# A change to a kernel

A Trainium2 kernel in Tile. Each change is traced through the code before it is run; then its result is given, and at the end why.

## The reference

~~~python
import jax, jax.numpy as jnp
from jax import lax
import numpy as np
D_MODEL = 1024
BATCH = 1
SEQ = 512
DEPTH = 2
GRID_W = 64
NA_WIN_ROWS = 8
NA_WIN_COLS = 16
NA_HEADS = 16
NA_HEAD_DIM = D_MODEL // NA_HEADS
MLA_HEADS = 16
MLA_Q_RANK = 384
MLA_KV_RANK = 256
MLA_NOPE = 64
MLA_ROPE = 32
MLA_V = 64
ROPE_BASE = 10000.0
Q_BLOCK = 128
PLE_DIM = 256
EPS = 1e-6
N_MIXERS = 2
N_A = (DEPTH + 1) // 2
N_B = DEPTH // 2
kernel_name = "hybrid_natten_mla_encoder"
def rmsnorm(x, g):
    xf = x.astype(jnp.float32)
    y = xf * lax.rsqrt(jnp.mean(xf * xf, axis=-1, keepdims=True) + EPS)
    return (y * g.astype(jnp.float32)).astype(x.dtype)
def rope_tables(seq, dim):
    inv = 1.0 / (ROPE_BASE ** (jnp.arange(0, dim, 2, dtype=jnp.float32) / dim))
    ang = jnp.arange(seq, dtype=jnp.float32)[:, None] * inv[None, :]
    return jnp.cos(ang), jnp.sin(ang)
def apply_rope(x, cos, sin):
    x1, x2 = jnp.split(x, 2, axis=-1)
    c = cos[None, :, None, :].astype(x.dtype)
    s = sin[None, :, None, :].astype(x.dtype)
    return jnp.concatenate([x1 * c - x2 * s, x1 * s + x2 * c], axis=-1)
def neighbourhood_attention(q, k, v, rpb):
    B, S, H, dh = q.shape
    rows = S // GRID_W
    kr = min(NA_WIN_ROWS, rows)
    kc = NA_WIN_COLS
    qg = q.reshape(B, rows, GRID_W, H, dh)
    kg = k.reshape(B, rows, GRID_W, H, dh)
    vg = v.reshape(B, rows, GRID_W, H, dh)
    cols = jnp.arange(GRID_W)
    col_start = jnp.clip(cols - kc // 2, 0, GRID_W - kc)
    col_idx = col_start[:, None] + jnp.arange(kc)[None, :]
    col_off = col_idx - cols[:, None] + (NA_WIN_COLS - 1)
    scale = dh ** -0.5
    def row_block(r):
        rs = jnp.clip(r - kr // 2, 0, rows - kr)
        q_r = lax.dynamic_index_in_dim(qg, r, axis=1, keepdims=False)
        k_band = lax.dynamic_slice_in_dim(kg, rs, kr, axis=1)
        v_band = lax.dynamic_slice_in_dim(vg, rs, kr, axis=1)
        k_win = k_band[:, :, col_idx]
        v_win = v_band[:, :, col_idx]
        row_off = rs + jnp.arange(kr) - r + (NA_WIN_ROWS - 1)
        bias = rpb[:, row_off[:, None, None], col_off[None, :, :]]
        bias = bias.transpose(0, 2, 1, 3).astype(jnp.float32)
        s = jnp.einsum('bwhd,biwjhd->bhwij', q_r, k_win).astype(jnp.float32) * scale
        s = (s + bias[None]).reshape(B, H, GRID_W, kr * kc)
        pr = jax.nn.softmax(s, axis=-1).reshape(B, H, GRID_W, kr, kc).astype(v.dtype)
        return jnp.einsum('bhwij,biwjhd->bwhd', pr, v_win)
    o = lax.map(row_block, jnp.arange(rows))
    return o.transpose(1, 0, 2, 3, 4).reshape(B, S, H, dh)
def block_attention(q, k, v):
    B, S, H, dqk = q.shape
    nb = S // Q_BLOCK
    qb = q.reshape(B, nb, Q_BLOCK, H, dqk).transpose(1, 0, 2, 3, 4)
    scale = dqk ** -0.5
    def one(qblk):
        s = jnp.einsum('bqhd,bkhd->bhqk', qblk, k).astype(jnp.float32) * scale
        pr = jax.nn.softmax(s, axis=-1).astype(v.dtype)
        return jnp.einsum('bhqk,bkhd->bqhd', pr, v)
    o = lax.map(one, qb)
    return o.transpose(1, 0, 2, 3, 4).reshape(B, S, H, v.shape[-1])
def mixer_na(xn, w_in, rpb, w_out):
    B, S, _ = xn.shape
    hd = NA_HEADS * NA_HEAD_DIM
    q, k, v, z = jnp.split(xn @ w_in, 4, axis=-1)
    shp = (B, S, NA_HEADS, NA_HEAD_DIM)
    o = neighbourhood_attention(q.reshape(shp), k.reshape(shp), v.reshape(shp), rpb)
    return (o.reshape(B, S, hd) * jax.nn.silu(z)) @ w_out
def mixer_mla(xn, w_in, q_norm, w_qb, kv_norm, w_kvb, w_out):
    B, S, _ = xn.shape
    H = MLA_HEADS
    c_q, c_kv, k_rope, z = jnp.split(
        xn @ w_in, [MLA_Q_RANK, MLA_Q_RANK + MLA_KV_RANK, MLA_Q_RANK + MLA_KV_RANK + MLA_ROPE], axis=-1)
    cos, sin = rope_tables(S, MLA_ROPE)
    q = (rmsnorm(c_q, q_norm) @ w_qb).reshape(B, S, H, MLA_NOPE + MLA_ROPE)
    q_nope, q_pe = jnp.split(q, [MLA_NOPE], axis=-1)
    q_pe = apply_rope(q_pe, cos, sin)
    kv = (rmsnorm(c_kv, kv_norm) @ w_kvb).reshape(B, S, H, MLA_NOPE + MLA_V)
    k_nope, v = jnp.split(kv, [MLA_NOPE], axis=-1)
    k_pe = apply_rope(k_rope[:, :, None, :], cos, sin)
    k = jnp.concatenate([k_nope, jnp.broadcast_to(k_pe, (B, S, H, MLA_ROPE))], axis=-1)
    q = jnp.concatenate([q_nope, q_pe], axis=-1)
    o = block_attention(q, k, v)
    return (o.reshape(B, S, H * MLA_V) * jax.nn.silu(z)) @ w_out
def setup_inputs(seed: int = 0) -> dict:
    key = jax.random.key(seed)
    ks = jax.random.split(key, 20)
    f32 = jnp.float32
    def w(k, shape, fan_in):
        return jax.random.normal(k, shape, f32) * fan_in ** -0.5
    def gain(k, shape):
        return 1.0 + 0.05 * jax.random.normal(k, shape, f32)
    na_in = 4 * NA_HEADS * NA_HEAD_DIM
    mla_in = MLA_Q_RANK + MLA_KV_RANK + MLA_ROPE + MLA_HEADS * MLA_V
    return {
        "x": jax.random.normal(ks[0], (BATCH, SEQ, D_MODEL), f32),
        "p": jax.random.normal(ks[1], (DEPTH, BATCH, SEQ, PLE_DIM), f32),
        "norm_g": gain(ks[2], (DEPTH, D_MODEL)),
        "na_w_in": w(ks[3], (N_A, D_MODEL, na_in), D_MODEL),
        "na_rpb": 0.1 * jax.random.normal(ks[4], (N_A, NA_HEADS, 2 * NA_WIN_ROWS - 1, 2 * NA_WIN_COLS - 1), f32),
        "na_w_out": w(ks[5], (N_A, NA_HEADS * NA_HEAD_DIM, D_MODEL), NA_HEADS * NA_HEAD_DIM),
        "mla_w_in": w(ks[6], (N_B, D_MODEL, mla_in), D_MODEL),
        "mla_q_norm": gain(ks[7], (N_B, MLA_Q_RANK)),
        "mla_w_qb": w(ks[8], (N_B, MLA_Q_RANK, MLA_HEADS * (MLA_NOPE + MLA_ROPE)), MLA_Q_RANK),
        "mla_kv_norm": gain(ks[9], (N_B, MLA_KV_RANK)),
        "mla_w_kvb": w(ks[10], (N_B, MLA_KV_RANK, MLA_HEADS * (MLA_NOPE + MLA_V)), MLA_KV_RANK),
        "mla_w_out": w(ks[11], (N_B, MLA_HEADS * MLA_V, D_MODEL), MLA_HEADS * MLA_V),
        "ple_norm": gain(ks[12], (DEPTH, D_MODEL)),
        "ple_w_gate": w(ks[13], (DEPTH, D_MODEL, D_MODEL), D_MODEL),
        "ple_w_proj": w(ks[14], (DEPTH, PLE_DIM, D_MODEL), PLE_DIM),
        "final_norm": gain(ks[15], (D_MODEL,)),
    }
def reference(x, p, norm_g, na_w_in, na_rpb, na_w_out, mla_w_in, mla_q_norm, mla_w_qb,
              mla_kv_norm, mla_w_kvb, mla_w_out, ple_norm, ple_w_gate, ple_w_proj, final_norm):
    for i in range(DEPTH):
        xn = rmsnorm(x, norm_g[i])
        j = i // N_MIXERS
        if i % N_MIXERS == 0:
            y = mixer_na(xn, na_w_in[j], na_rpb[j], na_w_out[j])
        else:
            y = mixer_mla(xn, mla_w_in[j], mla_q_norm[j], mla_w_qb[j],
                          mla_kv_norm[j], mla_w_kvb[j], mla_w_out[j])
        h = x + y
        gate = jax.nn.sigmoid(rmsnorm(h, ple_norm[i]) @ ple_w_gate[i])
        x = h + gate * (p[i] @ ple_w_proj[i])
    return rmsnorm(x, final_norm)
_drawn_inputs = setup_inputs
def setup_inputs(seed=0):
    import zlib
    import numpy as np
    out = dict(_drawn_inputs(seed))
    spreads = {}
    factors = {'norm_g': 6.554, 'na_rpb': 8.0, 'mla_q_norm': 8.0, 'mla_kv_norm': 8.0, 'ple_norm': 99.981}
    for name, (base, spread) in spreads.items():
        noise = np.random.default_rng([zlib.crc32(name.encode()), seed]).standard_normal(out[name].shape)
        drawn = base * np.exp(spread * noise) if base else spread * noise
        out[name] = __import__('jax').numpy.asarray(drawn.astype(out[name].dtype))
    for name, factor in factors.items():
        out[name] = (out[name] * factor).astype(out[name].dtype)
    return out
~~~

## The kernel

This version passes the check below. Parts that the changes do not touch are left out, as marked.

~~~python
from contextlib import ExitStack
import concourse.bass as bass
import concourse.tile as tile
from concourse import mybir
F32 = mybir.dt.float32
F32R = mybir.dt.float32r
AF = mybir.ActivationFunctionType
ALU = mybir.AluOpType
AX = mybir.AxisListType
PSUM = bass.MemoryType.PSUM
P = 128
S = 512
D = 1024
NT = S // P
KD = D // P
H = 16
EPS = 1e-6
NEG = -3.0e38
QSC = 96.0 ** -0.5
def win(t, r0, r1, off, dims):
    b = t[r0:r1]
    return bass.AP(tensor=b.tensor, offset=b.offset + off, ap=[list(b.ap[0])] + [list(d) for d in dims])
class Trunk:
    def __init__(self, tc, ctx, a, dbg=None):
        self.tc, self.nc, self.a = tc, tc.nc, a
        self.dbg = dbg or {}
        nc = self.nc
        ec = ctx.enter_context
        self.const = ec(tc.tile_pool(name="const", bufs=1))
        self.big = ec(tc.tile_pool(name="big", bufs=8))
        self.zp = ec(tc.tile_pool(name="zp", bufs=8))
        self.wp = ec(tc.tile_pool(name="wp", bufs=4))
        self.ps = ec(tc.tile_pool(name="ps", bufs=2, space=PSUM))
        self.ident = self.const.tile([P, P], F32, name="ident")
        nc.sync.dma_start(self.ident, a["ident"])
# ... lines 36 to 42 stand in the diff
        t = self.ps.tile([P, S], F32, name="ps_" + tag, tag=tag)
# ... lines 44 to 52 stand in the diff
        hi = pool.tile([P, 1024], F32R, name="whi", tag="whi", bufs=self.wxn if extra else 3)
        lo = pool.tile([P, 1024], F32R, name="wlo", tag="wlo", bufs=self.wxn if extra else 3)
        nc.scalar.activation(hi[:, :n], raw[:, :n], AF.Copy)
        nc.gpsimd.tensor_tensor(out=lo[:, :n], in0=raw[:, :n], in1=hi[:, :n].bitcast(F32), op=ALU.subtract)
        return hi, lo
    def split(self, hi, lo, src, scale=1.0):
        nc = self.nc
        nc.scalar.activation(hi, src, AF.Copy, scale=scale)
        if scale == 1.0:
            nc.vector.tensor_tensor(out=lo, in0=src, in1=hi.bitcast(F32), op=ALU.subtract)
        else:
            nc.vector.scalar_tensor_tensor(lo, src, scale, hi.bitcast(F32), op0=ALU.mult, op1=ALU.subtract)
    def move(self, dst, src):
        self.nc.sync.dma_start(dst.bitcast(F32), src.bitcast(F32))
    def mms(self, out, terms):
        nc = self.nc
        n = len(terms)
        for i, (l, r) in enumerate(terms):
            last = nc.tensor.matmul(out, l, r, start=i == 0, stop=i == n - 1)
        return last
    def rms(self, dst, src, g, n):
        nc = self.nc
        ss = self.small.tile([P, 1], F32, name="ss", tag="ss")
        rs = self.small.tile([P, 1], F32, name="rs", tag="rs")
        nc.scalar.activation(dst, src, AF.Square, accum_out=ss)
        nc.vector.tensor_scalar(ss, ss, 1.0 / n, EPS, op0=ALU.mult, op1=ALU.add)
        nc.gpsimd.tensor_tensor(out=rs, in0=ss, in1=self.half, op=ALU.pow)
        nc.vector.scalar_tensor_tensor(dst, src, rs, g, op0=ALU.mult, op1=ALU.mult)
    def bcast(self, pool, ap, n, name, tag=None, bufs=None):
        t = pool.tile([P, n], F32, name=name, tag=tag or name, bufs=bufs or 1)
        self.nc.sync.dma_start(t, bass.AP(tensor=ap.tensor, offset=ap.offset, ap=[[0, P], [1, n]]))
        return t
    def transposes(self, blocks):
        t = self.psum("T")
        for i, b in enumerate(blocks):
            self.nc.tensor.transpose(t[:, i * P:(i + 1) * P], b, self.ident)
        return t
    def rows_to_cols(self, xn, dst):
        for g in range(2):
            t = self.transposes([xn[:, (4 * g + i) * P:(4 * g + i + 1) * P] for i in range(4)])
            hi, lo = dst(g)
            self.split(hi, lo, t.rearrange("p (a b) -> p a b", a=4))
    def proj_T(self, out, w, xT):
        whi, wlo = w
        xh, xl = xT
        t = []
        W = lambda a, k: a[:, k * P:(k + 1) * P]
        X = lambda a, k: a[k // 4][:, k % 4, :]
        t += [(W(whi, k), X(xh, k)) for k in range(KD)]
        t += [(W(whi, k), X(xl, k)) for k in range(KD)]
        t += [(W(wlo, k), X(xh, k)) for k in range(KD)]
        return self.mms(out, t)
    def z_phase(self, wap, xT):
        zs = []
        for j in range(8):
            w = self.load_w(wap[j], 1024)
            ps = self.psum("mm")
            self.proj_T(ps, w, xT)
            z = self.zp.tile([P, S], F32, name="z", tag="z")
            self.nc.scalar.activation(z, ps, AF.Silu)
            zs.append(z)
        return zs
    def finish_pair(self, pool, OA, OB, z, oT, j):
# ... lines 116 to 118 left out
        nc.scalar.activation(tmp[0:64], OA[64:128], AF.Copy)
        nc.vector.tensor_tensor(out=u[0:64], in0=OA[0:64], in1=tmp[0:64], op=ALU.add)
        nc.scalar.activation(tmp[64:128], OB[0:64], AF.Copy)
        nc.vector.tensor_tensor(out=u[64:128], in0=OB[64:128], in1=tmp[64:128], op=ALU.add)
        nc.gpsimd.tensor_tensor(out=u, in0=u, in1=z, op=ALU.mult)
        hi = oT[0][j // 4][:, j % 4, :]
        lo = oT[1][j // 4][:, j % 4, :]
        nc.scalar.activation(hi, u, AF.Copy)
        nc.gpsimd.tensor_tensor(out=lo, in0=u, in1=hi.bitcast(F32), op=ALU.subtract)
# ... lines 128 to 132 left out
    def na_heads(self, pool, xT, zs, oT):
# ... lines 134 to 137 left out
        def project(j):
            if j % 2 == 0:
                g = j // 2
                wv = [self.load_w(a["na_v"][g, c], 1024) for c in range(2)]
                vts = V[g] = []
                for kt in range(4):
                    ps = self.psum("mm")
                    W = lambda s, k: wv[k // 4][s][:, (k % 4) * 256:(k % 4 + 1) * 256]
                    t = [(X(xh, k, kt), W(0, k)) for k in range(KD)]
                    t += [(X(xl, k, kt), W(0, k)) for k in range(KD)]
                    t += [(X(xh, k, kt), W(1, k)) for k in range(KD)]
                    self.mms(ps[:, :256], t)
                    vt = pool.tile([P, S], F32R, name="vt", tag="vt", bufs=8)
                    self.v_split(vt, ps[:, :256])
                    vts.append(vt)
            wq = self.load_w(a["na_qk"][j], 1024)
            psq = self.psum("mm")
# ... lines 155 to 157 left out
            nc.scalar.activation(sa[0:64], psq[0:64], AF.Copy, scale=0.125)
            nc.scalar.activation(sb[64:128], psq[64:128], AF.Copy, scale=0.125)
            nc.vector.scalar_tensor_tensor(sa[64:128], psq[0:64], 0.125, sa[0:64].bitcast(F32),
                                           op0=ALU.mult, op1=ALU.subtract)
            nc.vector.scalar_tensor_tensor(sb[0:64], psq[64:128], 0.125, sb[64:128].bitcast(F32),
                                           op0=ALU.mult, op1=ALU.subtract)
            s0 = []
            for s in (sa, sb):
# ... lines 166 to 168 left out
                s0.append(e0)
            wk = self.load_w(a["na_qk"][8 + j], 1024)
            psk = self.psum("mm")
            last = self.proj_T(psk, wk, xT)
# ... lines 173 to 175 left out
            nc.scalar.activation(da[0:64], psk[0:64], AF.Copy)
            nc.scalar.activation(da[64:128], psk[0:64], AF.Copy)
            nc.scalar.activation(db[64:128], psk[64:128], AF.Copy)
            nc.scalar.activation(db[0:64], psk[64:128], AF.Copy)
            nc.vector.tensor_tensor(out=kl[0:64], in0=psk[0:64], in1=da[0:64].bitcast(F32), op=ALU.subtract)
            nc.vector.tensor_tensor(out=kl[64:128], in0=psk[64:128], in1=db[64:128].bitcast(F32), op=ALU.subtract)
            A[j] = (sa, sb), s0, (da, db), kl
            return last
        def attend(j):
            sq, s0, dk, kl = A.pop(j)
            O = []
            for e in range(2):
                c = (2 * j + e) % 4 * P
                O.append(self.na_head(pool, 2 * j + e, sq[e], s0[e], dk[e], kl, 64 * e,
                                      [vt[:, c:c + P] for vt in V[j // 2]]))
            self.finish_pair(pool, O[0], O[1], zs[j], oT, j)
        last = project(0)
        for j in range(8):
            if j < 7:
                last = project(j + 1)
            attend(j)
        return last.ins
    def na_head(self, pool, h, sq, s0, dk, kl, r0, vh):
# ... lines 199 to 201 left out
        ex = pool.tile([P, 896], F32, name="ex", tag="ex", bufs=2)
# ... lines 203 to 206 left out
        for half in range(2):
            sp = self.psum("S")
# ... lines 209 to 220 left out
            for i in range(2):
                qt = 2 * half + i
                c = slice(qt, qt + 1)
                if qt == 0:
                    for r, sc in ((slice(0, 64), slice(0, 128)), (slice(64, 128), slice(128, 256))):
                        nc.vector.tensor_tensor_reduce(out=ex[r, 0:P], in0=sp[r, sc], in1=bias[r, 0:P], scale=1.0,
                                                       scalar=NEG, op0=ALU.add, op1=ALU.max, accum_out=mx[r, c])
                else:
                    nc.vector.tensor_tensor_reduce(out=ex[:, ecol(qt)], in0=sp[:, i * 256:(i + 1) * 256],
                                                   in1=bias[:, P:], scale=1.0, scalar=NEG, op0=ALU.add, op1=ALU.max,
                                                   accum_out=mx[:, c])
            hs = slice(2 * half, 2 * half + 2)
            nc.vector.tensor_scalar(mx[:, hs], mx[:, hs], -1.0, None, op0=ALU.mult)
            for i in range(2):
                qt = 2 * half + i
                e = ex[:, ecol(qt)]
                nc.scalar.activation(e, e, AF.Exp, bias=mx[:, qt:qt + 1], accum_out=sm[:, qt:qt + 1])
            nc.vector.reciprocal(rc[:, hs], sm[:, hs])
            for i in range(2):
                qt = 2 * half + i
                e = ex[:, ecol(qt)]
                nc.gpsimd.tensor_tensor(out=e, in0=e, in1=rc[:, qt:qt + 1].to_broadcast([P, e.shape[1]]), op=ALU.mult)
        pts = []
        E = lambda qt, s: ex[:, 256 * qt - 128 + s * P:256 * qt + s * P]
        for blocks in ([(0, ex[0:64, 0:P]), (64, E(1, 0)), (192, E(1, 1)), (320, E(2, 0))],
                       [(0, E(2, 1)), (128, E(3, 0)), (256, E(3, 1)), (384, ex[64:128, 0:P])]):
            t = self.psum("T")
            for c, b in blocks:
                r = b.shape[0]
                i = self.ident[64:128, 64:128] if c == 384 else self.ident[0:r, 0:r]
                nc.tensor.transpose(t[:, c:c + r], b, i)
            ph = pool.tile([P, S], F32R, name="ph", tag="pt", bufs=8)
            pl = pool.tile([P, S], F32R, name="pl", tag="pt", bufs=8)
            self.split(ph[:, :448], pl[:, :448], t[:, :448])
            pts.append((ph, pl))
        O = self.psum("O")
        n = 0
        for kt, o, g, c in ((0, 0, 0, 0), (2, 192, 1, 0), (1, 64, 0, 192), (3, 320, 1, 256)):
            w = 192 if kt in (0, 3) else 256
            for s in pts[g]:
                nc.tensor.matmul(O[:, o:o + w], vh[kt], s[:, c:c + w], start=n == 0, stop=n == 7,
                                 skip_group_check=True)
                n += 1
        return O
    @staticmethod
    def by_chunk(L, W):
        m = []
        for c in range(4):
            for s, r in ((0, 0), (1, 0), (0, 1)):
                m += [(L(s, k), W(r, k)) for k in (2 * c, 2 * c + 1)]
        return m
# ... lines 272 to 278 stand in the diff
                W = lambda s, k: ws[k // 2][s][:, (k % 2) * S:(k % 2 + 1) * S]
                m = self.by_chunk(L, W)
                with self.tc.issue_after(last_mm):
                    self.mms(ps, m)
                r = res[t][:, n * S:(n + 1) * S]
# ... lines 284 to 316 stand in the diff
                    after(t)
    def mla_c(self, pool, xT, cT, sets):
        nc, a = self.nc, self.a
        tok = pool.tile([P, NT, 2, 16], F32, name="tok", tag="tok", bufs=1)
        nc.sync.dma_start(tok, a["rope_tok"])
        gq = self.bcast(pool, a["q_norm"], 384, "gq")
        gkv = self.bcast(pool, a["kv_norm"], 256, "gkv")
        cs = [pool.tile([P, 672], F32, name=f"c{t}", tag="c", bufs=4) for t in range(NT)]
# ... lines 325 to 331 stand in the diff
                self.mms(ps[:, :wn], self.by_chunk(lambda s, k: L(xT[s], k, t), W))
                nc.scalar.activation(cs[t][:, w0:w0 + wn], ps[:, :wn], AF.Copy)
        slab_h = pool.tile([P, S], F32R, name="slab_h", tag="slab", bufs=2)
        slab_l = pool.tile([P, S], F32R, name="slab_l", tag="slab", bufs=2)
        for t in range(NT):
            c = cs[t]
            cn = pool.tile([P, 768], F32, name="cn", tag="cn", bufs=1)
            self.rms(cn[:, 0:384], c[:, 0:384], gq, 384)
            self.rms(cn[:, 384:640], c[:, 384:640], gkv, 256)
            cos, sin = tok[:, t, 0, :], tok[:, t, 1, :]
            x1, x2 = c[:, 640:656], c[:, 656:672]
            tp = pool.tile([P, 64], F32, name="tp", tag="tp", bufs=2)
            nc.vector.memset(cn[:, 640:672], 0.0)
            nc.vector.memset(cn[:, 736:768], 0.0)
            nc.vector.tensor_tensor(out=tp[:, 0:16], in0=x1, in1=cos, op=ALU.mult)
            nc.vector.tensor_tensor(out=tp[:, 16:32], in0=x2, in1=sin, op=ALU.mult)
            nc.vector.tensor_tensor(out=tp[:, 32:48], in0=x1, in1=sin, op=ALU.mult)
            nc.vector.tensor_tensor(out=tp[:, 48:64], in0=x2, in1=cos, op=ALU.mult)
            for b in (672, 704):
                nc.vector.tensor_tensor(out=cn[:, b:b + 16], in0=tp[:, 0:16], in1=tp[:, 16:32], op=ALU.subtract)
                nc.vector.tensor_tensor(out=cn[:, b + 16:b + 32], in0=tp[:, 32:48], in1=tp[:, 48:64], op=ALU.add)
            t1 = self.transposes([cn[:, i * P:(i + 1) * P] for i in range(4)])
            self.split(cT[0][:, 0:4, t * P:(t + 1) * P], cT[1][:, 0:4, t * P:(t + 1) * P],
                       t1.rearrange("p (a b) -> p a b", a=4))
            t2 = self.transposes([cn[:, i * P:(i + 1) * P] for i in range(4, 6)])
            self.split(cT[0][:, 4, t * P:(t + 1) * P], cT[1][:, 4, t * P:(t + 1) * P], t2[:, 0:P])
            self.split(slab_h[:, t * P:(t + 1) * P], slab_l[:, t * P:(t + 1) * P], t2[:, P:2 * P])
        for st in sets:
            for s, sl in enumerate((slab_h, slab_l)):
                self.move(st["ke"][s][64:96], sl[64:96])
                self.move(st["ko"][s][0:64], sl[0:64])
                self.move(st["qo"][s][0:32], sl[0:32])
    def mla_heads(self, pool, cT, sets, zs, oT):
        nc, a = self.nc, self.a
        rc_t = pool.tile([P, S], F32, name="rope_c", tag="rope_c", bufs=1)
        rs_t = pool.tile([P, S], F32, name="rope_s", tag="rope_s", bufs=1)
        nc.sync.dma_start(rc_t, a["rope_c"])
        nc.sync.dma_start(rs_t, a["rope_s"])
        swap = [(i + 16) % 32 for i in range(32)]
        ch, cl = cT
        def qproj(out, w, o):
            W = lambda s, k: w[s][:, o + k * P:o + (k + 1) * P]
            self.mms(out, [(W(0, k), ch[:, k, :]) for k in range(3)] + [(W(0, k), cl[:, k, :]) for k in range(3)]
                     + [(W(1, k), ch[:, k, :]) for k in range(3)])
        def kproj(out, w, o):
            W = lambda s, k: w[s][:, o + k * P:o + (k + 1) * P]
            return self.mms(out, [(W(0, k), ch[:, 3 + k, :]) for k in range(2)]
                            + [(W(0, k), cl[:, 3 + k, :]) for k in range(2)]
                            + [(W(1, k), ch[:, 3 + k, :]) for k in range(2)])
        R, V, W_, A = {}, {}, {}, {}
        def group(g):
            wr = self.load_w(a["mla_qr"][g], 384)
            psr = self.psum("mm")
            qproj(psr, wr, 0)
            xr = pool.tile([P, S], F32, name="xr", tag="ex", bufs=4)
            sw = pool.tile([P, S], F32, name="sw", tag="ex", bufs=4)
            nc.scalar.activation(xr, psr, AF.Copy)
            nc.vector.stream_shuffle(sw, xr, swap)
            nc.vector.tensor_tensor(out=xr, in0=psr, in1=rc_t, op=ALU.mult)
            nc.gpsimd.tensor_tensor(out=sw, in0=sw, in1=rs_t, op=ALU.mult)
# ... lines 392 to 394 left out
            nc.scalar.activation(rh, xr, AF.Copy)
            nc.gpsimd.tensor_tensor(out=rl, in0=xr, in1=rh.bitcast(F32), op=ALU.subtract)
            R[g] = rh, rl
            wkv = self.load_w(a["mla_kv"][g], 1024)
            vts = []
            for t in range(NT):
                ps = self.psum("mm")
                L = lambda s, k: cT[s][:, 3 + k, t * P:(t + 1) * P]
                W = lambda s, k: wkv[s][:, 512 + k * 256:512 + (k + 1) * 256]
                self.mms(ps[:, :256], [(L(0, k), W(0, k)) for k in range(2)] + [(L(1, k), W(0, k)) for k in range(2)]
                         + [(L(0, k), W(1, k)) for k in range(2)])
                vt = pool.tile([P, S], F32R, name="vt", tag="vt", bufs=8)
                self.v_split(vt, ps[:, :256])
                vts.append(vt)
            V[g] = vts
            W_[g] = wkv, self.load_w(a["mla_qn"][g], 768)
        def project(j):
            g, jj = j // 2, j % 2
            wkv, wn = W_[g]
            rh, rl = R[g]
            st = sets[j % 2]
            qe, qo, ke, ko = st["qe"], st["qo"], st["ke"], st["ko"]
            psq = self.psum("mm")
            qproj(psq, wn, jj * 384)
            for dst, r in ((qe, slice(0, 64)), (qo, slice(64, 128))):
                self.split(dst[0][r], dst[1][r], psq[r], QSC)
            for s, rr in enumerate((rh, rl)):
                self.move(qe[s][64:96], rr[64 * jj:64 * jj + 32])
                self.move(qo[s][32:64], rr[64 * jj + 32:64 * jj + 64])
            psk = self.psum("mm")
            last = kproj(psk, wkv, jj * 256)
            for dst, r in ((ke, slice(0, 64)), (ko, slice(64, 128))):
                self.split(dst[0][r], dst[1][r], psk[r])
            A[j] = (qe, qo), (ke, ko)
            return last
        def attend(j):
            q, k = A.pop(j)
            O = []
            for e in range(2):
                c = (2 * j + e) % 4 * P
                O.append(self.mla_head(pool, q[e], k[e], (96, 128)[e], [vt[:, c:c + P] for vt in V[j // 2]]))
            self.finish_pair(pool, O[0], O[1], zs[j], oT, j)
        group(0)
        last = project(0)
        for j in range(8):
            if j < 7:
                if j % 2 == 1:
                    group((j + 1) // 2)
                last = project(j + 1)
            attend(j)
        return last.ins
    def mla_head(self, pool, q, k, kk, vh):
        nc = self.nc
        mx = self.small.tile([P, 4], F32, name="mx", tag="mx")
        sm = self.small.tile([P, 4], F32, name="sm", tag="sm")
        rc = self.small.tile([P, 4], F32, name="rc", tag="rc")
        ph, pl = self.bigtile("pt_hi"), self.bigtile("pt_lo")
        for qt in range(NT):
            sp = self.psum("S")
            Q = lambda s: q[s][0:kk, qt * P:(qt + 1) * P]
            K = lambda s: k[s][0:kk, :]
            self.mms(sp, [(Q(0), K(0)), (Q(0), K(1)), (Q(1), K(0))])
            c = slice(qt, qt + 1)
            nc.vector.reduce_max(mx[:, c], sp, axis=AX.X, negate=True)
            ex = pool.tile([P, S], F32, name="ex", tag="ex", bufs=4)
            nc.scalar.activation(ex, sp, AF.Exp, bias=mx[:, c], accum_out=sm[:, c])
            nc.vector.reciprocal(rc[:, c], sm[:, c])
            nc.gpsimd.tensor_tensor(out=ex, in0=ex, in1=rc[:, c].to_broadcast([P, S]), op=ALU.mult)
            t = self.transposes([ex[:, i * P:(i + 1) * P] for i in range(4)])
            self.split(ph[:, :, qt * P:(qt + 1) * P], pl[:, :, qt * P:(qt + 1) * P],
                       t.rearrange("p (a b) -> p a b", a=4))
        O = self.psum("O")
        self.mms(O, [(vh[kt], ph[:, kt, :]) for kt in range(4)] + [(vh[kt], pl[:, kt, :]) for kt in range(4)])
        return O
    def run(self):
        tc, nc, a = self.tc, self.nc, self.a
        xT = ([self.bigtile(f"xh{g}") for g in range(2)], [self.bigtile(f"xl{g}") for g in range(2)])
        def colsT(xT, t):
            return lambda g: (xT[0][g][:, :, t * P:(t + 1) * P], xT[1][g][:, :, t * P:(t + 1) * P])
        with tc.tile_pool(name="pre", bufs=4, reuse_waits="tile") as pool:
            xt = []
            for t in range(NT):
                x = pool.tile([P, D], F32, name="x", tag="x")
                nc.sync.dma_start(x, a["x"][t])
# ... lines 479 to 484 stand in the diff
                self.rows_to_cols(xn, colsT(xT, t))
        zs = self.z_phase(a["na_z"], xT)
        oT = ([self.bigtile(f"oh{g}") for g in range(2)], [self.bigtile(f"ol{g}") for g in range(2)])
# ... lines 488 to 541 stand in the diff
def layouts(i):
    import numpy as np
    c = np.ascontiguousarray
    f = {}
    ord_ = np.arange(S).reshape(8, 64).T.reshape(S)
    f["x"] = c(i["x"][0][ord_].reshape(NT, P, D))
    f["pT"] = c(i["p"][:, 0][:, ord_].transpose(0, 2, 1).reshape(2, 2, P, S).transpose(0, 2, 1, 3).reshape(2, P, 1024))
    for n in ("norm_g", "ple_norm", "final_norm"):
        f[n] = c(i[n])
    f["q_norm"], f["kv_norm"] = c(i["mla_q_norm"][0]), c(i["mla_kv_norm"][0])
    def tiles(w, n):
        k, m = w.shape
        return w.reshape(k // P, P, m // n, n).transpose(2, 1, 0, 3)
    w = i["na_w_in"][0]
    f["na_qk"] = c(tiles(w[:, :2048], P).reshape(16, P, 1024))
    f["na_z"] = c(tiles(w[:, 3072:], P).reshape(8, P, 1024))
    f["na_v"] = c(tiles(w[:, 2048:3072], 256).reshape(4, P, 2, 1024).transpose(0, 2, 1, 3))
    def rows(w):
        return c(tiles(w, S).reshape(2, P, 4, 1024).transpose(0, 2, 1, 3))
    f["na_o"] = rows(i["na_w_out"][0])
    f["mla_o"] = rows(i["mla_w_out"][0])
    f["gate"] = c(np.stack([rows(i["ple_w_gate"][l]) for l in range(2)]))
    f["proj"] = c(np.stack([tiles(i["ple_w_proj"][l], S).reshape(2, P, 1024) for l in range(2)]))
    w = i["mla_w_in"][0]
    f["mla_c0"] = c(tiles(w[:, :384], 384).reshape(P, 4, 768).transpose(1, 0, 2))
    f["mla_c1"] = c(tiles(w[:, 384:672], 288).reshape(P, 4, 576).transpose(1, 0, 2))
    f["mla_z"] = c(tiles(w[:, 672:], P).reshape(8, P, 1024))
    w = i["mla_w_qb"][0].reshape(384, H, 96)
    nope = c(w[:, :, :64]).reshape(384, 1024)
    rope = c(w[:, :, 64:]).reshape(384, 512)
    f["mla_qn"] = c(tiles(nope, P).reshape(4, 2, P, 384).transpose(0, 2, 1, 3).reshape(4, P, 768))
    f["mla_qr"] = c(tiles(rope, P).reshape(4, P, 384))
    w = i["mla_w_kvb"][0].reshape(256, H, 128)
    kn = tiles(c(w[:, :, :64]).reshape(256, 1024), P).reshape(4, 2, P, 256).transpose(0, 2, 1, 3).reshape(4, P, 512)
    vv = tiles(c(w[:, :, 64:]).reshape(256, 1024), 256).reshape(4, P, 512)
    f["mla_kv"] = c(np.concatenate([kn, vv], axis=2))
    rpb = i["na_rpb"][0]
    qi = np.arange(P)[:, None]
    bias = np.full((H, P, 384), NEG, np.float32)
    def put(o, q, k):
        qr, qc, kr, kc = q % 8, q // 8, k % 8, k // 8
        st = np.clip(qc - 8, 0, 48)
        ok = (kc >= st) & (kc < st + 16)
        a0, a1 = np.broadcast_arrays(kr - qr + 7, kc - qc + 15)
        qq, ss = np.nonzero(ok)
        bias[:, qq, o + ss] = rpb[:, a0[qq, ss], a1[qq, ss]]
    put(0, np.where(qi < 64, qi, qi + 384), np.where(qi < 64, 0, 384) + np.arange(P)[None])
# ... lines 589 to 594 left out
    f["rope_tok"] = c(np.stack([cos, sin], 1).reshape(NT, P, 2, 16).transpose(1, 0, 2, 3))
# ... lines 596 to 598 left out
def kernel(**inputs):
# ... lines 600 to 606 left out
    a["out"] = nc.dram_tensor("out", (NT, P, D), F32, kind="ExternalOutput").ap()
    a["mla_c"] = [a["mla_c0"], a["mla_c1"]]
# ... lines 609 to 611 left out
    out = np.empty((1, S, D), np.float32)
    out[0, ord_] = r.results[0]["out"].reshape(S, D)
    return out
~~~

## The check

Each version is built for the chip and then run in the instruction-level simulator with its race detector on. The run must end, and the outputs must be finite and agree with the reference within bounds. A version can fail by a data race, a semaphore race, a deadlock, NaN or inf, wrong values, a read of memory that it has not written, or a refusal by the build. The simulator fills memory that was never written with NaN and refuses most reads of bytes that still belong to an earlier tile. Tile gives a tile its slot at its first write; tiles of one tag take their slots in the order in which the code first writes them, while other ready work may be reordered; a deadlock over slots is found when the kernel is built. The race detector takes semaphore waits and drains, with what follows from them, as order. Queue order serves between TensorE's matmuls and transposes, except in the row-tile case below; on another engine it does not order a compute instruction's write after an earlier compute instruction's read, whatever the distance. It also counts as data races, when nothing orders them, two engines on one PSUM bank and 32-partition quadrant, reads included; two matmuls from different row tiles of one tiling mode into one bank and quadrant; and two Pool instructions in which different Q7 cores both read or both write the same 16 partitions, the cores being counted from each operand's start partition. A wait on an engine's compute instruction covers its earlier compute instructions. Most reads of SBUF or PSUM bytes last written under another tensor's name are refused, padding included.

## Change 1, to the kernel above

~~~diff
--- before.py
+++ after.py
@@ -36,7 +36,10 @@
         self.half = self.const.tile([P, 1], F32, name="half")
         nc.vector.memset(self.half, -0.5)
         self.small = ec(tc.tile_pool(name="small", bufs=8))
-        self.wx, self.wn, self.wxn = None, 0, 0
+        self.wx, self.wxn = None, 0
+        dram = ec(tc.tile_pool(name="dram", bufs=4, space=bass.MemoryType.DRAM))
+        self.spill = [dram.tile([P, D], F32, name=f"spill{t}") for t in range(NT)]
+        self.pe = [[dram.tile([P, D], F32, name=f"pe{l}{t}") for t in range(NT)] for l in range(2)]
     def bigtile(self, name):
         return self.big.tile([P, 4, S], F32R, name=name, tag="big")
     def psum(self, tag, shape=(P, S)):
@@ -44,9 +47,6 @@
         return t
     def load_w(self, ap, n, extra=False):
         nc = self.nc
-        if extra:
-            extra = self.wn % (3 + self.wxn) >= 3
-            self.wn += 1
         pool = self.wx if extra else self.wp
         raw = self.wp.tile([P, 1024], F32, name="wraw", tag="wraw", bufs=3)
         nc.sync.dma_start(raw[:, :n], ap)
@@ -272,7 +272,7 @@
     def out_proj(self, wap, oT, res, after, last_mm):
         nc = self.nc
         for n in range(2):
-            ws = [self.load_w(wap[n, c], 1024, extra=True) for c in range(4)]
+            ws = [self.load_w(wap[n, c], 1024, extra=n == 1 or c == 3) for c in range(4)]
             for t in range(NT):
                 ps = self.psum("S" if n == 0 and t >= 2 else "mm")
                 L = lambda s, k: oT[s][k // 4][:, k % 4, t * P:(t + 1) * P]
@@ -284,33 +284,33 @@
                 nc.vector.tensor_tensor(out=r, in0=ps, in1=r, op=ALU.add)
                 if n == 1:
                     after(t)
+    def ple(self, pool, layer, tag, bufs):
+        nc, a = self.nc, self.a
+        pT = self.load_w(a["pT"][layer], 1024)
+        for n in range(2):
+            wj = self.load_w(a["proj"][layer, n], 1024)
+            for t in range(NT):
+                pp = self.psum("mm")
+                L = lambda s, k: pT[s][:, k * S + t * P:k * S + (t + 1) * P]
+                W = lambda s, k: wj[s][:, k * S:(k + 1) * S]
+                self.mms(pp, [(L(s, k), W(r, k)) for s, r in ((0, 0), (1, 0), (0, 1)) for k in range(2)])
+                o = pool.tile([P, S], F32, name="pe", tag=tag, bufs=bufs)
+                nc.scalar.activation(o, pp, AF.Copy)
+                nc.sync.dma_start(self.pe[layer][t][:, n * S:(n + 1) * S], o)
     def gate_phase(self, pool, layer, hnT, res, after):
         nc, a = self.nc, self.a
-        praw = self.wp.tile([P, 1024], F32, name="praw", tag="wraw", bufs=3)
-        nc.sync.dma_start(praw, a["pT"][layer])
-        ph = pool.tile([P, 1024], F32R, name="p_hi", tag="p_hi", bufs=1)
-        pl = pool.tile([P, 1024], F32R, name="p_lo", tag="p_lo", bufs=1)
-        nc.scalar.activation(ph, praw, AF.Copy)
-        nc.gpsimd.tensor_tensor(out=pl, in0=praw, in1=ph.bitcast(F32), op=ALU.subtract)
         for n in range(2):
-            ws = [self.load_w(a["gate"][layer, n, c], 1024, extra=True) for c in range(4)]
-            wj = self.load_w(a["proj"][layer, n], 1024, extra=True)
+            ws = [self.load_w(a["gate"][layer, n, c], 1024, extra=n == 1 or c == 3) for c in range(4)]
             for t in range(NT):
                 ps = self.psum("mm")
                 L = lambda s, k: hnT[t][:, s * KD + k, :]
                 W = lambda s, k: ws[k // 2][s][:, (k % 2) * S:(k % 2 + 1) * S]
                 self.mms(ps, self.by_chunk(L, W))
-                sg = pool.tile([P, S], F32, name="sg", tag="sg", bufs=3)
+                sg = pool.tile([P, S], F32, name="sg", tag="sg", bufs=2)
                 nc.scalar.activation(sg, ps, AF.Sigmoid)
-                pp = self.psum("S")
-                pT = (ph, pl)
-                L2 = lambda s, k: pT[s][:, k * S + t * P:k * S + (t + 1) * P]
-                W2 = lambda s, k: wj[s][:, k * S:(k + 1) * S]
-                m = [(L2(0, k), W2(0, k)) for k in range(2)]
-                m += [(L2(1, k), W2(0, k)) for k in range(2)]
-                m += [(L2(0, k), W2(1, k)) for k in range(2)]
-                self.mms(pp, m)
-                nc.vector.tensor_tensor(out=sg, in0=pp, in1=sg, op=ALU.mult)
+                pe = pool.tile([P, S], F32, name="pe", tag="pe", bufs=3)
+                nc.sync.dma_start(pe, self.pe[layer][t][:, n * S:(n + 1) * S])
+                nc.vector.tensor_tensor(out=sg, in0=pe, in1=sg, op=ALU.mult)
                 r = res[t][:, n * S:(n + 1) * S]
                 nc.vector.tensor_tensor(out=r, in0=r, in1=sg, op=ALU.add)
                 if n == 1:
@@ -325,7 +325,7 @@
         xh, xl = xT
         L = lambda s, k, t: s[k // 4][:, k % 4, t * P:(t + 1) * P]
         for part, (w0, wn) in enumerate(((0, 384), (384, 288))):
-            ws = [self.load_w(a["mla_c"][part][c], 2 * wn, extra=True) for c in range(4)]
+            ws = [self.load_w(a["mla_c"][part][c], 2 * wn, extra=c == 3) for c in range(4)]
             for t in range(NT):
                 ps = self.psum("mm")
                 W = lambda s, k: ws[k // 2][s][:, (k % 2) * wn:(k % 2 + 1) * wn]
@@ -479,6 +479,7 @@
                 xt.append(x)
                 if t == 0:
                     g0 = self.bcast(pool, a["norm_g"][0], D, "g0")
+            self.ple(pool, 0, "pe", 3)
             for t in range(NT):
                 xn = pool.tile([P, D], F32, name="xn", tag="xn", bufs=2)
                 self.rms(xn, xt[t], g0, D)
@@ -488,54 +489,53 @@
         with tc.tile_pool(name="na", bufs=2, reuse_waits="tile") as pool:
             last = self.na_heads(pool, xT, zs, oT)
         x1T = None
-        with tc.tile_pool(name="dram", bufs=4, space=bass.MemoryType.DRAM) as dram:
-            spill = [dram.tile([P, D], F32, name=f"spill{t}") for t in range(NT)]
-            for layer in range(2):
-                with tc.tile_pool(name=f"out{layer}", bufs=4, reuse_waits="tile") as pool:
-                    self.wx, self.wn, self.wxn = pool, 0, 4
-                    res = []
-                    for t in range(NT):
-                        r = pool.tile([P, D], F32, name="r", tag="r")
-                        nc.sync.dma_start(r, a["x"][t] if layer == 0 else spill[t])
-                        res.append(r)
-                    gp = self.bcast(pool, a["ple_norm"][layer], D, "gp")
-                    gn = self.bcast(pool, a["norm_g"][1] if layer == 0 else a["final_norm"], D, "gn")
-                    hnT = {}
-                    def norm_h(t):
-                        hn = pool.tile([P, D], F32, name="hn", tag="xn", bufs=2)
-                        self.rms(hn, res[t], gp, D)
-                        hnT[t] = self.big.tile([P, 2 * KD, P], F32R, name="hnT", tag="big")
-                        self.rows_to_cols(hn, lambda g: (hnT[t][:, 4 * g:4 * g + 4, :],
-                                                         hnT[t][:, KD + 4 * g:KD + 4 * g + 4, :]))
-                    self.out_proj(a["na_o"] if layer == 0 else a["mla_o"], oT, res, norm_h, last)
-                    if layer == 0:
-                        x1T = ([self.bigtile(f"x1h{g}") for g in range(2)], [self.bigtile(f"x1l{g}") for g in range(2)])
-                        def done(t):
-                            nc.sync.dma_start(spill[t], res[t])
-                            xn = pool.tile([P, D], F32, name="x1n", tag="xn", bufs=2)
-                            self.rms(xn, res[t], gn, D)
-                            self.rows_to_cols(xn, colsT(x1T, t))
-                    else:
-                        def done(t):
-                            y = pool.tile([P, D], F32, name="y", tag="xn", bufs=2)
-                            self.rms(y, res[t], gn, D)
-                            nc.sync.dma_start(a["out"][t], y)
-                    self.gate_phase(pool, layer, hnT, res, done)
-                if layer == 1:
-                    break
-                with tc.tile_pool(name="mla", bufs=2, reuse_waits="tile") as pool:
-                    cT = [pool.tile([P, 5, S], F32R, name=f"cT{s}", tag="cT", bufs=2) for s in range(2)]
-                    sets = []
-                    for i in range(2):
-                        sets.append({n: [pool.tile([P, S], F32R, name=f"{n}{i}{s}", tag="qk", bufs=16)
-                                         for s in range(2)] for n in ("qe", "qo", "ke", "ko")})
-                    with tc.tile_pool(name="mlac", bufs=2, reuse_waits="tile") as cpool:
-                        self.wx, self.wn, self.wxn = cpool, 0, 2
-                        self.mla_c(cpool, x1T, cT, sets)
-                    zs = self.z_phase(a["mla_z"], x1T)
-                    oT = ([self.bigtile(f"o1h{g}") for g in range(2)], [self.bigtile(f"o1l{g}") for g in range(2)])
-                    with tc.tile_pool(name="mlah", bufs=2, reuse_waits="tile") as hpool:
-                        last = self.mla_heads(hpool, cT, sets, zs, oT)
+        for layer in range(2):
+            with tc.tile_pool(name=f"out{layer}", bufs=4, reuse_waits="tile") as pool:
+                self.wx, self.wxn = pool, 5
+                res = []
+                for t in range(NT):
+                    r = pool.tile([P, D], F32, name="r", tag="r")
+                    nc.sync.dma_start(r, a["x"][t] if layer == 0 else self.spill[t])
+                    res.append(r)
+                gp = self.bcast(pool, a["ple_norm"][layer], D, "gp")
+                gn = self.bcast(pool, a["norm_g"][1] if layer == 0 else a["final_norm"], D, "gn")
+                hnT = {}
+                def norm_h(t):
+                    hn = pool.tile([P, D], F32, name="hn", tag="xn", bufs=2)
+                    self.rms(hn, res[t], gp, D)
+                    hnT[t] = self.big.tile([P, 2 * KD, P], F32R, name="hnT", tag="big")
+                    self.rows_to_cols(hn, lambda g: (hnT[t][:, 4 * g:4 * g + 4, :],
+                                                     hnT[t][:, KD + 4 * g:KD + 4 * g + 4, :]))
+                self.out_proj(a["na_o"] if layer == 0 else a["mla_o"], oT, res, norm_h, last)
+                if layer == 0:
+                    x1T = ([self.bigtile(f"x1h{g}") for g in range(2)], [self.bigtile(f"x1l{g}") for g in range(2)])
+                    def done(t):
+                        nc.sync.dma_start(self.spill[t], res[t])
+                        xn = pool.tile([P, D], F32, name="x1n", tag="xn", bufs=2)
+                        self.rms(xn, res[t], gn, D)
+                        self.rows_to_cols(xn, colsT(x1T, t))
+                else:
+                    def done(t):
+                        y = pool.tile([P, D], F32, name="y", tag="xn", bufs=2)
+                        self.rms(y, res[t], gn, D)
+                        nc.sync.dma_start(a["out"][t], y)
+                self.gate_phase(pool, layer, hnT, res, done)
+            if layer == 1:
+                break
+            with tc.tile_pool(name="mla", bufs=2, reuse_waits="tile") as pool:
+                cT = [pool.tile([P, 5, S], F32R, name=f"cT{s}", tag="cT", bufs=2) for s in range(2)]
+                sets = []
+                for i in range(2):
+                    sets.append({n: [pool.tile([P, S], F32R, name=f"{n}{i}{s}", tag="qk", bufs=16)
+                                     for s in range(2)] for n in ("qe", "qo", "ke", "ko")})
+                with tc.tile_pool(name="mlac", bufs=2, reuse_waits="tile") as cpool:
+                    self.wx, self.wxn = cpool, 2
+                    self.mla_c(cpool, x1T, cT, sets)
+                zs = self.z_phase(a["mla_z"], x1T)
+                oT = ([self.bigtile(f"o1h{g}") for g in range(2)], [self.bigtile(f"o1l{g}") for g in range(2)])
+                with tc.tile_pool(name="mlah", bufs=2, reuse_waits="tile") as hpool:
+                    last = self.mla_heads(hpool, cT, sets, zs, oT)
+                    self.ple(hpool, 1, "ex", 4)
 def trunk_kernel(tc, a):
     with ExitStack() as ctx:
         Trunk(tc, ctx, a).run()
~~~

### Trace

1. The diff, hunk by hunk.
 - `__init__`: `self.wn` goes. A DRAM pool `dram` (bufs 4) opens for the whole kernel, with `self.spill` (4 tiles) and `self.pe` (2 x 4 tiles, [128, 1024]).
 - `load_w`: the counter goes, so `extra` alone picks `self.wx` or `self.wp`.
 - `out_proj`: `extra=n == 1 or c == 3`.
 - New `ple`: weights through wp, PSUM tag "mm", SBUF tile under a passed tag, DMA to `self.pe`.
 - `gate_phase`: praw/p_hi/p_lo, the proj load and the PSUM "S" product go. A "pe" tile (bufs 3) is loaded from DRAM, and sg drops to 2 bufs.
 - `mla_c`: `extra=c == 3`.
 - `run`: `self.ple(pool, 0, "pe", 3)` in "pre"; wxn 4 becomes 5 in out; re-indentation; `self.ple(hpool, 1, "ex", 4)` after `mla_heads`.

2. Names. `self.wn` was read only in the removed lines of `load_w` and set in `run`; both are gone. `dram` is a local read by nested comprehensions in the same method, which is legal Python. `extra` feeds `bufs=self.wxn if extra else 3`, so wp tiles always carry 3 and wx tiles 5 (out) or 2 (mlac), constant within each pool. After cpool closes, `self.wx` still names it. z_phase, mla_heads and `ple` call `load_w` with `extra=False`, so the closed pool is not touched.

3. Weight slots in the out pools. wx tiles in code order: out_proj n=0 c3 is 1, n=1 c0..c3 are 2 to 5, gate n=0 c3 is 6, gate n=1 c0..c3 are 7 to 10. With 5 slots, tile 6 waits for tile 1, whose readers are the n=0 matmuls of out_proj. Tiles 7 to 10 wait for 2 to 5, read by out_proj n=1, all of which precede gate's matmuls. wp: out_proj n=0 c0..c2 take 3 slots, and gate n=0 c0..c2 wait for those. Does any matmul need four tiles of which one waits for the group itself? No: a group takes 3 from wp plus 1 from wx, or 4 from wx, and 4 <= 5. hi and lo follow the same counts.

4. `mla_c`: wxn is 2. Part 0 takes wp x3 and wx 1; part 1 takes wp x3 and wx 2. Part 1's wp tiles wait for part 0's matmuls, which need only part 0's tiles and PSUM "mm". Their readers are the ACT copies into `cs`, whose 4 slots cover all four t. No cycle.

5. wp slots in `ple`: pT holds one slot through both n, wj for n=0 a second, wj for n=1 the third. At most three are live. For layer 0 these are the first loads, and z_phase's first load reuses wj n=0's slot after the n=0 matmuls. For layer 1 the slots follow group(3): wr, wkv and the qn weights. pT takes wr's slot, free after the rope qproj. wj n=0 waits for qn, last read by `qproj` of project(7); wj n=1 waits for wkv, last read by `kproj` of project(7). These depend on nothing in `ple`. Afterwards out_proj of layer 1 loads wp c0 into wj n=0's slot, and `ple` needs nothing from out_proj. `with self.tc.issue_after(last_mm)` holds out_proj's matmuls behind project(7)'s last matmul only, an earlier instruction, so no edge points backwards.

6. wraw has 3 slots. Its readers are one ACT copy and one GpSimd subtract. Could a waiting hi slot block a raw needed earlier? Both raw and hi are first written in code order, so the head of each line always belongs to the oldest load, whose hi waits only for older matmuls. Closed by the order of steps 3 to 5.

7. PSUM. `ple` uses `self.psum("mm")`, a whole 2 KiB tile in a tag with 2 slots. Tags mm, S, T and O with 2 each make 8 banks; no tag is added. Gate no longer uses "S"; out_proj still takes it for n=0, t>=2. Each `mms` group starts its own bank with `start=i == 0`, and the Trainium skill's PSUM page on `first_mm` clearing a whole bank is met, since one group owns one bank. The ACT read of pp waits for the last matmul through Tile's tracking, and the next group on that slot waits for the read.

8. `ple` values. pT[layer] is [128, 1024] with k blocks of 512, and `k * S + t * P` selects 128 tokens. At t=3, k=1 the slice is 896:1024, in bounds. proj[layer, n] is [128, 1024] and `wj[s][:, k * S:(k + 1) * S]` is k block 0 or 1. Term order is (hi,hi), (lo,hi), (hi,lo) over k=0,1, the same six products as the removed list. The operands come from the same Copy/subtract split, now in `load_w`. The ACT Copy stores fp32 from PSUM and the DMA does not cast, so gate multiplies the same product with the sigmoid. Both lambdas are consumed inside the iteration that defines them.

9. The DRAM round trip. Writes: layer l, n, t to `self.pe[l][t][:, n*512:(n+1)*512]`, for all 8 (n, t). Reads use the same slices. Layer 0: written in "pre", read in out0. Layer 1: written at the end of trip layer=0, after `if layer == 1: break` was not taken, read in out1. Every byte is written under its own tile first. The two halves are disjoint columns. The Trainium skill's DMA page says that a DMA reading what an earlier DMA wrote needs the first one's completion semaphore, since the same queue does not order these two. These are Tile DRAM tiles, so the RAW is tracked as it is for `spill`.

10. Are eight pe tiles too many for bufs=4? The const pool has bufs=1 and keeps both `ident` (name "ident") and `half` (name "half") live throughout, so tiles with different names and no tag do not share a slot. The names pe00 to pe13 differ, as do spill0 to spill3. Were all eight pe tiles on one tag, pe1t is first written after gate_phase(0) has read pe0t. The const pool's naming speaks against that.

11. SBUF. The out pool before: r 16, gp 4, gn 4, xn 8, p_hi/p_lo 8, wx 32, sg 6 = 78 KiB. After: 16+4+4+8, wx 5 x 8 = 40, sg 4, pe 6 = 82 KiB. Permanent: big 64, zp 16, wp 36 = 116 KiB, plus under 2 KiB of small and const tiles. The total is about 200 KiB against roughly 208 KiB usable. Pre gains 6 KiB to 34 KiB, far below that. mlac and mlah do not grow: "ex" already has 4 slots of 2 KiB, and `ple`'s tile is the same [128, 512] fp32.

12. Slot reuse of "ex" and "pe". In mlah, the first `ple` tiles wait for ex tiles of attend(7), whose readers are the PE transposes. Those tiles need PSUM "T" and the big pt tiles, not `ple`. Each o is written by ACT and read by an output DMA, then released on that DMA's completion. When hpool closes, out1 takes over the bytes; those waits include the last DMA reads, and the same form already occurs where `nc.sync.dma_start(self.spill[t], res[t])` ends out0 before mla takes its space. In gate, pe has 3 slots and sg 2: each is freed by the VectorE multiply or add of its own t, which needs only this t's matmuls and DMA.

13. Legality. `tensor_tensor(out=sg, in0=pe, in1=sg)` has both SBUF inputs starting at partition 0, hence one quadrant. PSUM is read by ACT only in `ple`; GpSimd touches SBUF only, and its subtract in `load_w` keeps all operands at partition 0. The DMA endpoints are SBUF and DRAM.

14. Re-indentation. `self.spill` replaces `spill` in both the read and `done`; `x1T`, `oT`, `last` and `colsT` keep their scope. `zs` and the big tiles are unchanged in order, so the 8-slot "big" rotation is unchanged.

15. Weighing. No fault follows from the printed lines. The riskiest new access is gate's load of `self.pe[layer][t][:, n * S:(n + 1) * S]`, closed by `nc.sync.dma_start(self.pe[layer][t][:, n * S:(n + 1) * S], o)` earlier in program order on a tracked tile. What remains is the DRAM tag naming. The forecast is a pass.

Verdict before the run: it passes the check (chance of passing: 87 in 100).

### Result

The version passed the check.

## Why change 1 passed

A near version produced NaN or inf:

~~~text
NonfiniteError: pe10_87 has 65536 nan elements, 100%
~~~

From that version to this one:

~~~diff
--- before.py
+++ after.py
@@ -536,4 +536,5 @@
                 with tc.tile_pool(name="mlah", bufs=2, reuse_waits="tile") as hpool:
                     last = self.mla_heads(hpool, cT, sets, zs, oT)
+                    self.ple(hpool, 1, "ex", 4)
 def trunk_kernel(tc, a):
     with ExitStack() as ctx:
~~~

The easiest place to break is the new read in `gate_phase`, `nc.sync.dma_start(pe, self.pe[layer][t][:, n * S:(n + 1) * S])`. It takes a product that is no longer computed beside it, from a DRAM tile that another phase must fill.

For layer 0, `self.ple(pool, 0, "pe", 3)` in "pre" writes all eight slices. For layer 1 the only writer is `self.ple(hpool, 1, "ex", 4)` after `mla_heads`.

The near version differs by that one line. Its message names `pe10`, the tile for layer 1, t=0, with 65536 NaN elements. That is 128 x 512, exactly the n=0 half which the first layer 1 load reads. Without the call those bytes were never written, and the simulator fills such memory with NaN.

The deciding rule comes from the check: memory that was never written is filled with NaN, so the bytes that a load reads from a DRAM tile must be written before that load. With the call, writer and reader use the same slices of the same tiles. The Trainium skill's DMA page says that one queue does not order a read after an earlier DMA's write, so the completion wait is needed; Tile derives it from the tracked access. The race detector reported nothing; a chip was not run.

The trace in hindsight. The forecast was right. Step 9 decided it: it listed writer and reader for both layers and found the same slices, "written at the end of trip layer=0". The near version confirms that this call is the only source for layer 1. Step 10 rested on a guess about how names become tags in the DRAM pool; the pass does not show the tag rule itself. The recounted sums hold: out pool 78 to 82 KiB, permanent 116 KiB, "pre" 34 KiB, and 4 wx tiles needed against 5. The pass also settles the doubt about slot cycles in the weight pools.

To carry over. When a product is moved out of a phase into DRAM tiles that are filled earlier, match each load's layer, tile and column slice to a store, for every trip of the outer loop, and confirm that each call that stores is really present before that load.
